# A change to a kernel

A Trainium2 kernel in raw Bass. Each change is traced through the code before it is run; then its result is given, and at the end why.

## The inputs

From the reference program:

~~~python
D_MODEL = 1024
BATCH = 1
SEQ = 128
DEPTH = 2
DEC_BATCH = 1
DEC_SEQ = 512
PAST_LEN = 128
GRID_W = 64
N_EVEN = (DEPTH + 1) // 2
N_ODD = DEPTH // 2
EPS = 1e-6
Q_BLOCK = 128
ROPE_BASE = 10000.0
B_HEADS = 8
B_KV_HEADS = 2
B_HEAD_DIM = 64
A_HEADS = 4
A_QK_DIM = 64
A_V_DIM = 128
A_CHUNK = 64
EVEN_IN = B_HEADS * B_HEAD_DIM + 2 * B_KV_HEADS * B_HEAD_DIM + A_HEADS * (2 * A_QK_DIM + 2 * A_V_DIM) + 4 * A_HEADS
EVEN_MIX = B_HEADS * B_HEAD_DIM + A_HEADS * A_V_DIM
C_HEADS = 8
C_Q_LORA = 384
C_KV_LORA = 256
C_NOPE = 64
C_ROPE = 32
C_V = 64
D_RNN = 512
RG_BLOCKS = 8
RG_BW = D_RNN // RG_BLOCKS
RG_C = 8.0
CONV_W = 4
CONV_LEFT = 2
ODD_IN = C_Q_LORA + C_KV_LORA + C_ROPE + 2 * D_RNN
ODD_MIX = C_HEADS * C_V + D_RNN
N_EXPERTS = 16
EXPERT_FF = 512
EC_CAPACITY = 2
kernel_name = 'hybrid_diffusion_prefix_step'
~~~

The reference program's inputs, by name, type and shape:

~~~text
x_prompt: float32 [1, 128, 1024]
x_sample: float32 [1, 512, 1024]
state_mlstm_C: float32 [1, 1, 2, 4, 64, 128]
state_mlstm_n: float32 [1, 1, 2, 4, 64]
state_mlstm_m: float32 [1, 1, 2, 4]
cache_gqa_k: float32 [1, 1, 128, 2, 64]
cache_gqa_v: float32 [1, 1, 128, 2, 64]
cache_mla_ckv: float32 [1, 1, 128, 256]
cache_mla_krope: float32 [1, 1, 128, 32]
state_rglru_h: float32 [1, 1, 2, 512]
c: float32 [1, 1024]
c_ctx: float32 [1024]
norm1_w: float32 [2, 1024]
norm2_w: float32 [2, 1024]
final_norm_w: float32 [1024]
ada_w: float32 [2, 1024, 6144]
ada_b: float32 [2, 6144]
ev_w_in: float32 [1, 1024, 2320]
ev_w_out: float32 [1, 1024, 1024]
gqa_q_norm: float32 [1, 64]
gqa_k_norm: float32 [1, 64]
mlstm_gate_b: float32 [1, 16]
mlstm_norm_w: float32 [1, 512]
od_w_in: float32 [1, 1024, 1696]
od_w_out: float32 [1, 1024, 1024]
mla_q_norm: float32 [1, 384]
mla_kv_norm: float32 [1, 256]
mla_w_uq: float32 [1, 384, 768]
mla_w_ukv: float32 [1, 256, 1024]
rg_conv_w: float32 [1, 4, 512]
rg_conv_b: float32 [1, 512]
rg_wa: float32 [1, 2, 8, 64, 64]
rg_ba: float32 [1, 2, 512]
rg_wx: float32 [1, 2, 8, 64, 64]
rg_bx: float32 [1, 2, 512]
rg_lambda: float32 [1, 2, 512]
router_w: float32 [2, 1024, 16]
exp_w_gate: float32 [2, 16, 1024, 512]
exp_w_up: float32 [2, 16, 1024, 512]
exp_w_down: float32 [2, 16, 512, 1024]
~~~

## The kernel

This version passes the check below. Parts that the changes do not touch are left out, as marked.

~~~python
import itertools
import math
from contextlib import ExitStack
import concourse.bass as bass
from concourse import mybir
F32 = mybir.dt.float32
F32R = mybir.dt.float32r
U32 = mybir.dt.uint32
I32 = mybir.dt.int32
BF16 = mybir.dt.bfloat16
ALU = mybir.AluOpType
ACT = mybir.ActivationFunctionType
AX = mybir.AxisListType
P = 128
D = 1024
KD = D // P
# ... lines 17 to 37 left out
NE, FF = 16, 512
CAPS, CAPP = NS * 2 // NE, NP * 2 // NE
CAP = CAPS + CAPP
FB = FF // P
# ... lines 42 to 53 left out
class Carve:
    def __init__(self, ap, at=0):
        self.ap, self.at = ap, at
    def __call__(self, *dims):
# ... lines 58 to 67 left out
        return a.rearrange(spec, **{k: v for k, v in zip(names[1:], dims[1:])})
def build(nc, A, O):
    ctx = ExitStack()
    with ctx:
# ... lines 72 to 99 left out
        psum = ctx.enter_context(nc.psum_tensor("psum", [P, 8, 512], F32))
        def bank(n, w=512):
# ... lines 102 to 147 left out
        GR = 52
# ... lines 149 to 200 left out
        def front():
            s = {n: sem("f0_" + n) for n in ("consts", "cin", "silu", "fixed", "ada", "row_act", "row_dve", "modT", "modcol", "recip", "diag", "tmp", "tmpa", "xhigh",
                                             "gb", "ssq", "root", "own", "mown", "turned", "mm", "act", "dve",
                                             "used", "rows", "stored0", "stored1", "bias0", "bias1", "xlow", "whigh", "wlow", "zero", "m0", "tabs", "late", "ones",
# ... lines 205 to 214 left out
            ROWS = 5 * KD
# ... lines 216 to 227 left out
            plan = [("rows", 0), ("xs", 0), ("modcols", 0), ("turn", 0), ("split", 0), ("xs", 1), ("apply", 0), ("turn", 1), ("unit", 0), ("xs", 2), ("apply", 1),
# ... lines 229 to 262 left out
            with nc.Block("front") as block:
                @block.sync
                def _(sp):
# ... lines 266 to 301 left out
                    for p, (c, k) in enumerate(pieces):
# ... lines 303 to 315 left out
                        if p % KD == 3 and p > KD:
                            sp.wait_ge(s["rows"], p // KD)
# ... lines 318 to 321 left out
                    sp.wait_ge(s["rows"], len(pieces) // KD)
# ... lines 323 to 332 left out
                def _(pe):
# ... lines 334 to 369 left out
                    def piece(n):
# ... lines 371 to 375 left out
                        if k == 0 and n >= 2 * KD:
                            pe.wait_ge(s["rows"], n // KD - 1)
# ... lines 378 to 445 left out
                def _(act):
# ... lines 447 to 499 left out
                    for what, n in plan:
                        if what == "rows":
# ... lines 502 to 537 left out
                def _(dve):
# ... lines 539 to 583 left out
                    def gate(step):
                        both = ((slice(0, 20), P - 1), (slice(32, GR), 0))
                        if step == 1:
                            dve.wait_ge(s["zero"], 1)
                            dve.wait_ge(s["gT"], 1)
                            for q, _ in both:
                                dve.tensor_copy(g_f[q], psum[q, 4, P:2 * P]).then_inc(s["gL"], 1)
                            for q, _ in both:
# ... lines 592 to 605 left out
                            for q, e in both:
# ... lines 607 to 616 left out
                            dve.sem_inc(s["S"], 1)
                        elif step == 3:
# ... lines 619 to 622 left out
                            for q, e in both:
# ... lines 624 to 631 left out
                            for q, e in both:
# ... lines 633 to 677 left out
                    for what, n in plan:
                        if what == "rows":
# ... lines 680 to 709 left out
                        elif what == "piece" and n % KD == KD - 1:
# ... lines 711 to 714 left out
                            dve.sem_inc(s["rows"], 1)
# ... lines 716 to 737 left out
        def mlstm():
            s = {n: sem("ml_" + n) for n in ("kw", "upd", "carry", "qw", "qt", "qc", "ow",
                                             "mask", "E", "st", "W", "inter", "out", "own", "dn", "fwd", "both", "sq", "root",
                                             "last_root", "halves", "ready", "turned", "copied", "h")}
# ... lines 742 to 763 left out
            with nc.Block("mlstm") as block:
                @block.gpsimd
                def _(pool):
# ... lines 767 to 775 left out
                    both = (slice(0, 64), slice(64, P))
                    def key_halves(g):
                        own, other = both[g], both[1 - g]
# ... lines 779 to 788 left out
                def _(pe):
# ... lines 790 to 807 left out
                    def bounds(i, d):
# ... lines 809 to 811 left out
                        pe.matmul(bank(2 + d).rearrange("p (i n) -> p i n", i=4), identb[:, :], maskb[:, d, :].unsqueeze(1).to_broadcast([P, 4, P]),
                                  start=True, stop=False, skip_group_check=True)
                        for n in range(4):
                            r, j = n // 2, n % 2
                            mm = pe.matmul(psum[:, 2 + d, n * P:(n + 1) * P], pick[0:64 + GR, 32 * d + AH * t + 2 * j + r:32 * d + AH * t + 2 * j + r + 1].to_broadcast([64 + GR, P]), nm_r[0:64 + GR, :],
                                           start=False, stop=(n == 3), skip_group_check=True)
# ... lines 818 to 827 left out
                    def from_state(i, d):
                        t = order[i]
                        for j in range(2):
                            for r in range(2):
                                pe.matmul(psum[:, 4 + 2 * d + r, j * 129:(j + 1) * 129], mq1[r * 64:r * 64 + 64, d, j, t * P:(t + 1) * P],
                                          state(d, turn_of(d, t))[r * 64:r * 64 + 64, j, :], start=(j == 0), stop=False, skip_group_check=True)
                    def from_tile(i, d):
                        t = order[i]
                        pe.wait_ge(s["W"], 2 * i + d + 1)
                        for j in range(2):
                            for r in range(2):
                                mm = pe.matmul(psum[:, 4 + 2 * d + r, j * 129:(j + 1) * 129], E[:, i % 2, d, 2 * r + j, :],
                                               values_of(t)[:, 2 * j + r, :], start=(t == PT and j == 0), stop=(j == 1), skip_group_check=True)
                        mm.then_inc(s["out"], 1)
                    def turn(n):
                        t = order[n]
                        pe.wait_ge(s["ready"], n + 1)
# ... lines 845 to 856 left out
                    for i, t in enumerate(order):
# ... lines 858 to 868 left out
                        if i:
                            pe.wait_ge(s["both"], i)
# ... lines 871 to 878 left out
                def _(act):
# ... lines 880 to 895 left out
                    def squares(i):
                        act.wait_ge(s["both"], i + 1)
# ... lines 898 to 925 left out
                def _(dve):
# ... lines 927 to 965 left out
                    def backward(i):
# ... lines 967 to 975 left out
                        ins.then_inc(s["both"], 1)
# ... lines 977 to 982 left out
                    def gated(n):
# ... lines 984 to 988 left out
                        ins.then_inc(s["ready"], 1)
# ... lines 990 to 1021 left out
        def attention(name, heads, scale, q_of, k_of, v_of, slots, tmp, extra=None, short=0):
# ... lines 1023 to 1038 left out
            def rows(u):
# ... lines 1040 to 1050 left out
            with nc.Block(name) as block:
# ... lines 1052 to 1144 left out
                def _(act):
                    if "scalar" in extra:
                        extra["scalar"](act)
                    for i in range(N + NB - 1):
# ... lines 1149 to 1155 left out
                        if i < N:
# ... lines 1157 to 1159 left out
                            act.activation(rows(i), scores(i), ACT.Exp, bias=nb[:, i % NB:i % NB + 1], scale=scale,
# ... lines 1161 to 1219 left out
        EXPERT_ORDER = [(0, 0), (1, 0)]
# ... lines 1221 to 1223 left out
        PLACE_OF = {w: m for m, w in enumerate(EXPERT_ORDER)}
# ... lines 1225 to 1228 left out
        SLOT_AT = [("ring", 4 * 4096), ("ring", 5 * 4096), ("extra", 0), ("proj", PROJ_SLOT), ("ring", 2 * 4096), ("ring", 0), ("ring", 3 * 4096), ("ring", 4096),
                   ("xT", 0), ("xT", 4096), ("hold", 0)]
        NSLOT = len(SLOT_AT)
        AT_ONCE = 4
        LAST_SLOTS = (2, 7, 3, 8)
        wraw = [nc.alloc_sbuf_tensor_at(f"wraw{i}", [P, 4096], F32, offset=place[n] + 4 * at) for i, (n, at) in enumerate(SLOT_AT)]
        PARTS = 4
        SLOT_OF = [m % NSLOT for m in range(3 * NE - 4)] + list(LAST_SLOTS)
        FREED_BY = [max([x for x in range(m) if SLOT_OF[x] == SLOT_OF[m]], default=None) for m in range(3 * NE)]
        def load_piece(sp, l, m, i, ready):
# ... lines 1239 to 1244 left out
            sp.dma_start(wraw[SLOT_OF[m]][:, i * w:(i + 1) * w], piece).then_inc(ready[SLOT_OF[m]], 16)
        def load_weights(sp, l, m, ready):
            for i in range(PARTS):
                load_piece(sp, l, m, i, ready)
        def landed(m):
            return 16 * PARTS * SLOT_OF[:m + 1].count(SLOT_OF[m])
# ... lines 1251 to 1253 left out
        PICK = projf[:, EXPERT_TOP - FB * CAP:EXPERT_TOP]
        chan = Carve(projf, 800)(5, KD)
        scale_of, shift_of = chan[:, 0:2], chan[:, 2:4]
        def out_and_route(l, early, ready, following, x_in, final_w=None):
# ... lines 1258 to 1323 left out
            ROWS, AT, ROUNDS = (B0 + NE, NE), (0, CAPS), (CAPS // 8, CAPP // 8)
# ... lines 1325 to 1328 left out
            def choose(dve, own, c):
                a, rows = aff[c], ROWS[c]
                for r in range(ROUNDS[c]):
                    at = AT[c] + 8 * r
                    v8 = vals[0:rows, at:at + 8]
                    own.link(dve.max(v8, a))
                    own.link(dve.max_index(iu[0:rows, at:at + 8], v8, a))
# ... lines 1336 to 1345 left out
            def sync_after(sp, selected):
                sp.wait_ge(s["lg"], TILES)
                sp.wait_ge(s["st"], 16 * ST)
                load_weights(sp, l, AT_ONCE + 4, ready)
                sp.wait_ge(selected, 1)
                load_weights(sp, l, AT_ONCE + 5, ready)
# ... lines 1352 to 1354 left out
                load_weights(sp, l, AT_ONCE + 6, ready)
# ... lines 1356 to 1421 left out
            then = experts(l, ready, routed, following, x_in, final_w)
            with nc.Block(f"out_{l}") as block:
                @block.sync
                def _(sp):
# ... lines 1426 to 1431 left out
                    with nc.allow_non_contiguous_dma(reason="64-byte rows"):
# ... lines 1433 to 1437 left out
                    for m in range(AT_ONCE):
                        load_weights(sp, l, m, ready)
# ... lines 1440 to 1449 left out
                    for k in range(KD):
# ... lines 1451 to 1454 left out
                        for m in range(2):
                            load_piece(sp, l, AT_ONCE + 2 * (k // PARTS) + m, k % PARTS, ready)
# ... lines 1457 to 1669 left out
        def experts(l, ready, routed, following, x_in, final_w=None):
# ... lines 1671 to 1679 left out
            xgT, hidT_even = cs(2, KD, CAP), cs(FB, CAP)
            hidT = (hidT_even, hid[:, 0:FB * CAP].rearrange("p (f c) -> p f c", c=CAP))
            sgT = sg[:, 0:FB * CAP]
            WT = 64
# ... lines 1684 to 1691 left out
            def hidden_banks(e):
                return (5, 3) if e % 2 else (2, 6)
            def down_banks(e):
                return (4, 7) if e < NE - 1 else (2, 6)
            def sync(sp):
# ... lines 1697 to 1703 left out
                for m in range(NSLOT, M):
                    sp.wait_ge(s["mm"], FREED_BY[m] + 1)
                    load_weights(sp, l, m, ready)
                if following:
                    following["sync_last"](sp, s["mm"])
                sp.wait_ge(s["mm"], PLACE_OF[1, NE - 1] + 1)
                sp.dma_start(ids[0:CAP, :], A["token_ids"].to_broadcast([CAP, NT])).then_inc(s["ids"], 16)
                if final_w:
                    sp.dma_start(projf[:, D:2 * D], A["final_norm_w"].rearrange("(a n) -> a n", a=1).to_broadcast([P, D])).then_inc(final_w, 16)
                sp.wait_ge(s["sc"], 16 * (NE - 1))
                for t in range(TILES):
                    sp.dma_start(xr[:, t, :], x_rows[t * P:(t + 1) * P, :]).then_inc(x_in[t], 16)
            def gpsimd(pool):
                def gather(e):
                    if e >= 3:
                        pool.wait_ge(s["xT"], 2 * e)
                    pool.indirect_dma_start(xg[0:CAP, e % 2, :], None, xm_rows,
                                            bass.IndirectOffsetOnAxis(ap=idx[:, e:e + 1], axis=0)).then_inc(s[f"gat{e % 2}"], 16)
                def scatter(e):
                    pool.wait_ge(s["ys"], e + 1)
                    pool.indirect_dma_start(x_rows, bass.IndirectOffsetOnAxis(ap=idx[:, e:e + 1], axis=0), ye[0:CAP, :], None,
                                            compute_op=ALU.add).then_inc(s["sc"], 16)
                routed["pool_samples"](pool)
                pool.indirect_dma_start(xg[0:CAPS, 1, :], None, xm_rows[0:NS, :],
                                        bass.IndirectOffsetOnAxis(ap=idx[0:CAPS, 1:2], axis=0)).then_inc(s["gat1"], 16)
                routed["pool_prompts"](pool)
                gather(2)
                routed["pool_rows"](pool)
                for e in range(NE):
                    if 1 <= e < NE - 2:
                        gather(e + 2)
                    if e:
                        scatter(e - 1)
                if following:
                    following["gpsimd_last"](pool)
                pool.wait_ge(s["sc"], 16 * (NE - 1))
            def tensor(pe):
                def turn_rows(e, rows):
                    for h in range(2):
                        for k in range(4):
                            mm = pe.transpose(bank(h)[:, k * CAP + rows.start:k * CAP + rows.stop], xg[rows, e % 2, 4 * h + k::KD], ident[rows, rows])
                        mm.then_inc(s["xT"], 1)
                def turn(e):
                    pe.wait_ge(s[f"gat{e % 2}"], 16 * ((e - 1) // 2 + 1))
                    pe.wait_ge(s["xca"], e + 1)
                    pe.wait_ge(s["xcd"], e + 1)
                    turn_rows(e, slice(0, CAP))
                def samples(b, xs, pair, first, last):
                    for q in range(4):
                        mm = pe.matmul(psum[quad(q, 32), b, :], xs[:, quad(q % 2, 32)], pair[q // 2], start=first, stop=last)
                    return mm
                def prompts(b, xs, pair, first, last):
                    for q in range(4):
                        mm = pe.matmul(psum[quad(q, CAPP), b, 0:QP], xs[:, CAPS:CAP], pair[q // 2][:, q % 2 * QP:(q % 2 + 1) * QP],
                                       start=first, stop=last)
                    return mm
                def first_hidden():
                    pe.wait_ge(s["selc"], 1)
                    for k in range(4):
                        mm = pe.transpose(bank(k // 2)[:, k % 2 * P:(k % 2 + 1) * P], picked_s[:, k, :], ident[:, :])
                    mm.then_inc(s["xT"], 2)
                    for m in (0, 1):
                        pe.wait_ge(ready[m], landed(m))
                    pairs = [[wraw[m][:, k * 512:(k + 1) * 512] for m in (0, 1)] for k in range(KD)]
                    for n, k in enumerate((0, 4, 1, 5, 2, 6, 3, 7)):
                        if n < 3:
                            pe.wait_ge(s["xk"], n + 1)
                        elif n == 3:
                            pe.wait_ge(s["xca"], 1)
                        elif n == 4:
                            pe.wait_ge(s["xcd"], 1)
                        if n == 2:
                            routed["tensor_chosen"](pe)
                        if n == 5:
                            routed["tensor_prompts"](pe, s["sel"])
                        if n == 7:
                            pe.wait_ge(s["selc"], 2)
                            for j in range(2):
                                mm = pe.transpose(bank(j)[:, 0:P], picked_p[:, j, :], ident[:, :])
                            mm.then_inc(s["xT"], 2)
                        samples(2, xgT[:, 0, k, :], pairs[k], n == 0, n == KD - 1)
                    pe.wait_ge(s["xca"], 2)
                    pe.wait_ge(s["xcd"], 2)
                    for k in range(KD):
                        if k == 4:
                            pe.wait_ge(s["gat1"], 16)
# ... lines 1790 to 1814 stand in the diff
                        mm = pe.transpose(bank(6)[:, f * CAP:(f + 1) * CAP], hid[0:CAP, f * P:(f + 1) * P], ident[0:CAP, 0:CAP])
                    mm.then_inc(s["hT"], 1)
                def down(e):
                    m = PLACE_OF[2, e]
                    if e:
                        pe.wait_ge(s["hid"], e + 1)
                    else:
                        pe.wait_ge(s["hs"], 4)
                    if 0 < e < NE - 1:
                        pe.wait_ge(s["ys"], e)
                    pe.wait_ge(ready[SLOT_OF[m]], landed(m))
                    b, bp = down_banks(e)
                    for f in range(FB):
                        pair = [wraw[SLOT_OF[m]][:, f * D + c * 512:f * D + (c + 1) * 512] for c in range(2)]
                        samples(b, hidT[e % 2][:, f, :], pair, f == 0, f == FB - 1)
                        mm = prompts(bp, hidT[e % 2][:, f, :], pair, f == 0, f == FB - 1)
                    mm.then_inc(s["mm"], 1)
                routed["tensor_choice"](pe, s["sel"])
                first_hidden()
                for e in range(1, NE):
                    into_hidden(e, 0)
                    if e == 1:
                        turn_first_hidden()
                    elif e < NE - 1:
                        turn(e + 1)
                    into_hidden(e, 1)
                    if e == 1:
                        turn(2)
                    down(e - 1)
                if following:
                    following["tensor_last"](pe)
                down(NE - 1)
                keep_busy(pe, 30 if following else 18, 5)
            def scalar(act):
                def modulate(e, conds):
                    for k in range(4):
                        for c in conds:
                            lo, hi = ((0, CAPS), (CAPS, CAP))[c]
                            ins = act.activation(xgT[:, e % 2, k, lo:hi], bank(0)[:, k * CAP + lo:k * CAP + hi], ACT.Identity,
                                                 scale=scale_of[:, c, k:k + 1], bias=shift_of[:, c, k:k + 1])
                    ins.then_inc(s["xca"], 1)
                def modulate_picked(k):
                    return act.activation(xgT[:, 0, k, 0:CAPS], bank(0)[:, k % 4 * P + k // 4 * CAPS:k % 4 * P + (k // 4 + 1) * CAPS], ACT.Identity,
                                          scale=scale_of[:, 0, k:k + 1], bias=shift_of[:, 0, k:k + 1])
                def modulate_prompts(k):
                    return act.activation(xgT[:, :, k, CAPS:CAP], bank(0)[:, 16 * k:16 * k + 2 * CAPP].rearrange("p (e n) -> p e n", e=2), ACT.Identity,
                                          scale=scale_of[:, 1, k:k + 1], bias=shift_of[:, 1, k:k + 1])
                def turned_rows(e):
                    act.wait_ge(s["xT"], 2 * e + 3)
                    if e >= 2:
                        act.wait_ge(s["mm"], PLACE_OF[1, e - 2] + 1)
                    modulate(e, (0, 1) if e > 1 else (0,))
                def turned_first_hidden():
# ... lines 1868 to 1874 stand in the diff
                    act.wait_ge(s["mm"], PLACE_OF[1, 0] + 1)
                    b, bp = FIRST_BANKS
                    act.activation(sg[S2, 0:FF], psum[0:CAPS, b, :], ACT.Silu).then_inc(s["hs"], 1)
                    for q in range(2):
                        act.activation(sg[quad(2 + q, CAPP), FF:FF + QP], psum[quad(q, CAPP), bp, 0:QP], ACT.Silu).then_inc(s["hs"], 1)
                routed["scalar_prompts"](act)
                act.wait_ge(s["sel"], 1)
                act.activation(picked_s, bank(1).rearrange("p (k d) -> p k d", k=4), ACT.Copy).then_inc(s["selc"], 1)
                act.wait_ge(s["xT"], 2)
                for k in (0, 4, 1):
                    modulate_picked(k).then_inc(s["xk"], 1)
                modulate_picked(5).then_inc(s["xca"], 1)
                act.wait_ge(s["sel"], 2)
                act.activation(picked_p, bank(3)[:, 0:256].rearrange("p (k d) -> p k d", k=2), ACT.Copy).then_inc(s["selc"], 1)
                act.wait_ge(s["xT"], 4)
                for k in (0, 2, 4):
                    modulate_prompts(k)
                modulate_prompts(6).then_inc(s["xca"], 1)
                turned_rows(1)
                gate_first_hidden()
                turned_first_hidden()
                for e in range(1, NE):
                    if e + 1 < NE:
                        turned_rows(e + 1)
                    gate_hidden(e)
                def result_high(c):
                    part = slice(c * 512, (c + 1) * 512)
                    act.wait_ge(s["last"], 3 * (c + 1))
                    act.activation(y_high[0:CAP, part], y_last[0:CAP, part], ACT.Copy).then_inc(s["lasthigh"], 1)
                if following:
                    following["scalar_last"](act, s["mm"], result_high)
                else:
                    for c in range(2):
                        result_high(c)
            def vector(dve, own):
                def modulate(e, conds):
                    for k in range(4, KD):
                        for c in conds:
                            lo, hi = ((0, CAPS), (CAPS, CAP))[c]
                            at = (k - 4) * CAP
                            ins = dve.tensor_scalar(xgT[:, e % 2, k, lo:hi], bank(1)[:, at + lo:at + hi], scale_of[:, c, k:k + 1], shift_of[:, c, k:k + 1],
                                                    ALU.mult, ALU.add)
                    ins.then_inc(s["xcd"], 1)
                def modulate_picked(k):
                    return dve.tensor_scalar(xgT[:, 0, k, 0:CAPS], bank(1)[:, (k % 4 - 2) * P + k // 4 * CAPS:(k % 4 - 2) * P + (k // 4 + 1) * CAPS], scale_of[:, 0, k:k + 1], shift_of[:, 0, k:k + 1],
                                             ALU.mult, ALU.add)
                def modulate_prompts(k):
                    return dve.tensor_scalar(xgT[:, :, k, CAPS:CAP], bank(1)[:, 16 * (k - 1):16 * (k - 1) + 2 * CAPP].rearrange("p (e n) -> p e n", e=2),
                                             scale_of[:, 1, k:k + 1], shift_of[:, 1, k:k + 1], ALU.mult, ALU.add)
                def turned_rows(e):
                    dve.wait_ge(s["xT"], 2 * e + 4)
                    if e >= 2:
                        dve.wait_ge(s["mm"], PLACE_OF[1, e - 2] + 1)
                    modulate(e, (0, 1) if e > 1 else (0,))
                def hidden(e):
                    if e == 1:
                        dve.wait_ge(s["hT"], 1)
# ... lines 1932 to 1937 stand in the diff
                    dve.wait_ge(s["hs"], 1)
                    b, bp = FIRST_BANKS
                    dve.tensor_tensor(hid[0:CAPS, :], sg[S2, 0:FF], psum[S2, b, :], ALU.mult)
                    dve.wait_ge(s["hs"], 3)
                    for q in range(2):
                        ins = dve.tensor_tensor(hid[CAPS:CAP, q * QP:(q + 1) * QP], sg[quad(2 + q, CAPP), FF:FF + QP], psum[quad(2 + q, CAPP), bp, 0:QP], ALU.mult)
                    ins.then_inc(s["hid"], 1)
                def weigh_sample(e, y, c):
                    rows = slice(c * CAPS, (c + 1) * CAPS)
                    return dve.scalar_tensor_tensor(out=y[0:CAPS, c * 512:(c + 1) * 512], in0=psum[rows, down_banks(e)[0], :], scalar=gd[rows, 0, e:e + 1], in1=g2s[rows, :],
                                                    op0=ALU.mult, op1=ALU.mult)
                def weigh_prompt(e, y, q):
                    rows = quad(q, CAPP)
                    return dve.scalar_tensor_tensor(out=y[CAPS:CAP, q * QP:(q + 1) * QP], in0=psum[rows, down_banks(e)[1], 0:QP],
                                                    scalar=gd[rows, 1, e:e + 1], in1=g2p[rows, :], op0=ALU.mult, op1=ALU.mult)
                def weigh(e):
                    dve.wait_ge(s["mm"], PLACE_OF[2, e] + 1)
                    if e:
                        dve.wait_ge(s["sc"], 16 * e)
                    else:
                        dve.wait_ge(s["g2"], 16 * 6)
                        dve.wait_ge(s["copies"], 6)
                    for c in range(2):
                        weigh_sample(e, ye, c)
                    for q in range(4):
                        ins = weigh_prompt(e, ye, q)
                    ins.then_inc(s["ys"], 1)
                routed["vector_choice"](dve, own)
                dve.wait_ge(s["xT"], 2)
                for k in (2, 6, 3):
                    modulate_picked(k)
                modulate_picked(7).then_inc(s["xcd"], 1)
                routed["vector_chosen"](dve)
                dve.wait_ge(s["xT"], 4)
                for k in (1, 3, 5):
                    modulate_prompts(k)
                modulate_prompts(7).then_inc(s["xcd"], 1)
                for c in range(2):
                    dve.tensor_copy(gd[c * CAPS:(c + 1) * CAPS, 0, :], gate[0:CAPS, :]).then_inc(s["copies"], 1)
                for q in range(4):
                    dve.tensor_copy(gd[quad(q, CAPP), 1, :], gate[CAPS:CAP, :]).then_inc(s["copies"], 1)
                turned_rows(1)
                first_hidden()
                for e in range(1, NE):
                    if e + 1 < NE:
                        turned_rows(e + 1)
                    hidden(e)
                    weigh(e - 1)
                dve.tensor_copy(idf[0:CAP, :], idx[:, NE - 1:NE]).then_inc(s["copies"], 1)
                if following:
                    following["vector_before"](dve)
                dve.wait_ge(s["ids"], 16)
                dve.wait_ge(s["copies"], 7)
                dve.tensor_scalar(pick_last[0:CAP, :], ids[0:CAP, :], idf[0:CAP, :], None, ALU.is_equal)
                dve.wait_ge(s["mm"], M)
                for c in range(2):
                    for q in (2 * c, 2 * c + 1):
                        weigh_prompt(NE - 1, y_last, q).then_inc(s["last"], 1)
                    weigh_sample(NE - 1, y_last, c).then_inc(s["last"], 1)
                for c in range(2):
                    part = slice(c * 512, (c + 1) * 512)
                    dve.wait_ge(s["lasthigh"], c + 1)
                    dve.tensor_tensor(y_low[0:CAP, part], y_last[0:CAP, part], y_high[0:CAP, part], ALU.subtract)
                if following:
                    following["vector_after"](dve)
            return {"sync": sync, "gpsimd": gpsimd, "tensor": tensor, "scalar": scalar, "vector": vector}
        pc = Carve(projf)
        po = pc(TILES, ODD_TOK)
        XL = NT + 7
        XS, XPR = 2, NS + 5
        CW, CP = XPR + NP - XS + 1, XPR - XS
        xp = pc(4, XL)
        xg = pc(4, NT)
        rgbd_at = pc.at
        rgbd = pc(16, P)
        xc = [pc(CW)] + [xp[:, f, 0:CW] for f in range(3)]
        tabs_c, kr_rows = pc(ST, 2, CROPE), pc(CROPE)
        rgbd_low = Carve(proj_r, rgbd_at)(16, P)
        wkv = rgbd.rearrange("p a n -> p (a n)")
        wkn, wvc = (wkv[:, i * 1024:(i + 1) * 1024].rearrange("p (k n) -> p k n", k=2) for i in range(2))
# ... lines 2018 to 2036 left out
        ROWS = [("rg_conv_w", 16), ("rg_conv_b", 4), ("rg_ba", 8), ("rg_bx", 8), ("rg_lambda", 8), ("state_rglru_h", 8)]
        NROW = 5 * KD + sum(c for _, c in ROWS)
        row_at = dict(zip([nm for nm, _ in ROWS], itertools.accumulate([5 * KD] + [c for _, c in ROWS])))
# ... lines 2040 to 2051 left out
        def odd_weight(i):
# ... lines 2053 to 2056 left out
            else:
                pieces = [ring_r[:, at:at + (b - a) * n].rearrange("p (k n) -> p k n", n=n) for (a, b), at in zip(parts, high_at)]
            columns = [x[:, k, :] for x, (a, b) in zip(pieces, parts) for k in range(b - a)]
            return (cube(ringf, raw_at, n), list(zip(parts, pieces)), cube(ring_r, raw_at, n),
                    A["od_w_in"][0, :, c:c + n].rearrange("(k p) n -> p k n", p=P), columns)
        odd_w = [odd_weight(i) for i in range(len(ODD_CUTS))]
        def odd_ahead():
            s = {n: sem("n1a_" + n) for n in ("rows", "turnrows", "par", "own", "whigh", "w0", "w1", "w2")}
            def sync_first(sp):
                for cond in range(2):
                    sp.dma_start(prow[2 * KD * cond:2 * KD * (cond + 1), :], mod_rows[1, cond, 0:2 * D].rearrange("(k p) -> k p", p=P)).then_inc(s["rows"], 16)
                sp.dma_start(prow[4 * KD:5 * KD, :], A["norm1_w"][1].rearrange("(k p) -> k p", p=P)).then_inc(s["rows"], 16)
                for nm, c in ROWS:
                    a = A[nm]
                    names = {3: "a b (f p) -> (a b f) p", 2: "a (f p) -> (a f) p", 4: "a b c (f p) -> (a b c f) p"}[len(a.shape)]
                    sp.dma_start(prow[row_at[nm]:row_at[nm] + c, :], a.rearrange(names, p=P)).then_inc(s["rows"], 16)
# ... lines 2073 to 2076 left out
            def tensor_last(pe):
                pe.wait_ge(s["rows"], 16 * 9)
# ... lines 2079 to 2109 left out
        def odd_front(x_in):
# ... lines 2111 to 2163 left out
            with nc.Block("odd_front") as block:
# ... lines 2165 to 2610 left out
                def _(pool):
# ... lines 2612 to 2617 left out
                    for n in range(8):
                        pool.wait_ge(s["sg"], 2 * n + 2)
                        for (lo, w), at in zip(SPANS, (0, CP)):
# ... lines 2621 to 2712 left out
        ready = expert_semaphores(0)
        x_in = [sem(f"x1_in{t}") for t in range(TILES)]
        out_and_route(0, early, ready, odd_ahead(), x_in)
# ... lines 2716 to 2723 left out
        ready = expert_semaphores(1)
        x_in = [sem(f"x2_in{t}") for t in range(TILES)]
        final_w = sem("f_w")
        out_and_route(1, early, ready, None, x_in, final_w)
# ... lines 2728 to 2773 left out
~~~

## The check

Each version is built for the chip and then run in the instruction-level simulator with its race detector on. The run must end, and the outputs must be finite and agree with the reference within bounds. A version can fail by a data race, a semaphore race, a deadlock, NaN or inf, wrong values, a read of memory that it has not written, or a refusal by the build. The simulator fills memory that was never written with NaN and refuses most reads of bytes that still belong to an earlier tile. The race detector takes semaphore waits and drains, with what follows from them, as order. Queue order serves between TensorE's matmuls and transposes, except in the row-tile case below; on another engine it does not order a compute instruction's write after an earlier compute instruction's read, whatever the distance. It also counts as data races, when nothing orders them, two engines on one PSUM bank and 32-partition quadrant, reads included; two matmuls from different row tiles of one tiling mode into one bank and quadrant; and two Pool instructions in which different Q7 cores both read or both write the same 16 partitions, the cores being counted from each operand's start partition. A wait on an engine's compute instruction covers its earlier compute instructions. Most reads of SBUF or PSUM bytes last written under another tensor's name are refused, padding included.

## Change 1, to the kernel above

~~~diff
--- before.py
+++ after.py
@@ -1790,25 +1790,21 @@
                             turn_rows(1, slice(0, CAPS))
                         mm = prompts(4, xgT[:, 0, k, :], pairs[k], k == 0, k == KD - 1)
                     mm.then_inc(s["mm"], 2)
-                def into_hidden(e, h):
-                    both = (PLACE_OF[0, e], PLACE_OF[1, e])
-                    if h == 0:
+                def into_hidden(e, n):
+                    m, b = PLACE_OF[n, e], hidden_banks(e)[n]
+                    if n == 0:
                         pe.wait_ge(s["xca"], e + 2)
                         pe.wait_ge(s["xcd"], e + 2)
                         if e >= 2:
                             pe.wait_ge(s["hid"], e - 1)
-                        for m in both:
-                            pe.wait_ge(ready[SLOT_OF[m]], landed(m))
-                    for k in range(4 * h, 4 * h + 4):
-                        rows = xgT[:, e % 2, k, :]
-                        for m, b in zip(both, hidden_banks(e)):
-                            for f in range(FB):
-                                for c in range(0, P, WT):
-                                    at = k * 512 + f * P + c
-                                    mm = pe.matmul(psum[c:c + WT, b, f * CAP:(f + 1) * CAP], wraw[SLOT_OF[m]][:, at:at + WT], rows,
-                                                   start=(k == 0 and f == 0), stop=(k == KD - 1), skip_group_check=True)
-                    if h:
-                        mm.then_inc(s["mm"], 2)
+                    pe.wait_ge(ready[SLOT_OF[m]], landed(m))
+                    for k in range(KD):
+                        for f in range(FB):
+                            for c in range(0, P, WT):
+                                at = k * 512 + f * P + c
+                                mm = pe.matmul(psum[c:c + WT, b, f * CAP:(f + 1) * CAP], wraw[SLOT_OF[m]][:, at:at + WT], xgT[:, e % 2, k, :],
+                                               start=(k == 0 and f == 0), stop=(k == KD - 1), skip_group_check=True)
+                    mm.then_inc(s["mm"], 1)
                 def turn_first_hidden():
                     pe.wait_ge(s["hid"], 1)
                     for f in range(FB):
@@ -1868,7 +1864,7 @@
                     act.wait_ge(s["hT"], 1)
                     act.activation(hidT[0], bank(6)[:, 0:FB * CAP].rearrange("p (k c) -> p k c", k=FB), ACT.Copy).then_inc(s["hs"], 1)
                 def gate_hidden(e):
-                    act.wait_ge(s["mm"], PLACE_OF[1, e] + 1)
+                    act.wait_ge(s["mm"], PLACE_OF[0, e] + 1)
                     act.wait_ge(s["hid"], e)
                     act.activation(sgT, bank(hidden_banks(e)[0], FB * CAP), ACT.Silu).then_inc(s["hs"], 1)
                 def gate_first_hidden():
@@ -1932,6 +1928,7 @@
                     else:
                         dve.wait_ge(s["mm"], PLACE_OF[2, e - 2] + 1)
                     dve.wait_ge(s["hs"], 4 + e)
+                    dve.wait_ge(s["mm"], PLACE_OF[1, e] + 1)
                     dve.tensor_tensor(hidT[e % 2], sgT.rearrange("p (f c) -> p f c", c=CAP), bank(hidden_banks(e)[1], FB * CAP).rearrange("p (f c) -> p f c", c=CAP),
                                       ALU.mult).then_inc(s["hid"], 1)
                 def first_hidden():
~~~

### Trace

1. The hunks, in order.
 - `into_hidden(e, h)` becomes `into_hidden(e, n)`. The old form ran half the k range over both the gate matrix and the up matrix; the new form runs all 8 k over one matrix `n`. It touches `wraw`, `xgT[:, e % 2]`, PSUM banks `hidden_banks(e)[n]` and the semaphores `ready`, `xca`, `xcd`, `hid`, `mm`. The increment of `mm` goes from 2 after the second call to 1 after each call.
 - `gate_hidden(e)` waits on `mm` at `PLACE_OF[0, e] + 1` instead of `PLACE_OF[1, e] + 1`, then reads the gate bank and writes `sgT`.
 - vector `hidden(e)` gains `dve.wait_ge(s["mm"], PLACE_OF[1, e] + 1)` before it reads the up bank.

2. Values of `mm`. The start of `EXPERT_ORDER` is `[(0, 0), (1, 0)]` and its remaining lines are left out. The issue order on TensorE is first hidden (+2), then for each e the pair, then `down(e - 1)`. Since the passing waits use PLACE + 1 as a count, the places that fit are (0,e) = 3e-1, (1,e) = 3e, (2,e-1) = 3e+1, with (2,15) = 47.
 New counts: after the first hidden `mm` = 2. For e = 1, n = 0 gives 3 = PLACE_OF[0,1] + 1, n = 1 gives 4 = PLACE_OF[1,1] + 1, and `down(0)` gives 5. For e = 8: 24, 25, 26. For e = 15: 45, 46, 47, then `down(15)` gives 48 = M. Totals are unchanged, so every old wait is still reachable. Only TensorE increments `mm`, and the skill's TensorE page says matmuls complete in program order, so no two increments can meet a wait in a different order.

3. Accumulation. Does the new loop break a group? `start=(k == 0 and f == 0)` fires once for each c (0 and 64) in bank b. The Trainium skill's PSUM page says that a first matmul clears the bank's bits on the quadrants it writes. For c = 0 these are partitions 0-63, for c = 64 partitions 64-127, so the two do not clear each other. At k = 0, f = 1..3 find clear bits and overwrite disjoint columns `f * CAP`; k = 1..7 add. One bank is now finished before the other begins. Between the two calls come transposes into banks 0 and 1 (`turn`) or bank 6 (`turn_first_hidden`, e = 1, where the hidden banks are 5 and 3). No open group lies in those banks, so the sums hold.

4. Gate bank read early. `gate_hidden(e)` now can run while TensorE still issues the n = 1 matmuls. For odd e ScalarE reads bank 5 while TensorE writes bank 3; for even e it is bank 2 against bank 6. In between `turn(e + 1)` writes banks 0 and 1. Is the gate bank complete at that point? `mm` = 3e comes from the last gate matmul (k = 7, f = 3, c = 64), and that wait covers the earlier ones. Different banks do not collide. VectorE at that time reads bank 1 in `turned_rows`, or banks 4 and 7 in `weigh`, none of them 5 or 2. This overlap is clean.

5. Bank reuse across experts. At e = 3, n = 0 writes bank 5 again after `pe.wait_ge(s["hid"], e - 1)`, that is hid >= 2. The increments of `hid` are 1 from `first_hidden` and e + 1 from `hidden(e)`, so 2 means `hidden(1)` finished, and that waited `hs` 5 from `gate_hidden(1)`. Both banks 5 and 3 are therefore free, and n = 1 follows on the same queue. At e = 2, bank 2 needs hid >= 1; bank 6 was read by the copy in `turned_first_hidden`, whose increment makes `hs` 4, and `down(0)` waited `hs` 4 before e = 2 began. At e = 1, bank 3 held `picked_p`'s source, covered by `selc` 2. At e = 15, `down(15)` uses banks 2 and 6 after hid >= 16, past every reader for e = 14.

6. `sgT`. Can the earlier gate write overtake a reader? `act.wait_ge(s["hid"], e)` still stands, and hid = e means `hidden(e - 1)` has read `sgT`. Closed by that line.

7. The up bank on VectorE. `hs` >= 4 + e no longer implies that the up matmuls ended, which would race on the up bank. The added `dve.wait_ge(s["mm"], PLACE_OF[1, e] + 1)` stands directly before the `tensor_tensor`: for e = 1 it wants 4, for e = 8 it wants 25, for e = 15 it wants 46, each after n = 1's final matmul. The hazard is real in kind and that line removes it. The operands are unchanged: one PSUM input, one SBUF input.

8. `xgT` lifetime. n = 1 now reads k = 0..3 after `turn(e + 1)`. Could half `e % 2` be overwritten? `turned_rows(e + 1)` writes the other half, and waits `PLACE_OF[1, e - 1] + 1`, the last read of that half. `turned_rows(e + 2)` writes this half only after `PLACE_OF[1, e] + 1`, so after n = 1, on ScalarE and on VectorE alike. ScalarE's weaker wait in `gate_hidden` was not what held it back.

9. Weights. Each call waits its own `ready[SLOT_OF[m]]` at `landed(m)`. Refill waits `FREED_BY[m] + 1`: m = 13 reuses slot 2, freed by m = 2 = (0,1), at mm >= 3. In the new code that comes before the up pass, but n = 0 has by then read all 8 k of slot 2, and n = 1 reads slot 3. At the end m = 44 in slot 2 waits 36, whose x = 35 = (0,12), wholly consumed by its own call. The ready counts stay separate, because a refill starts only after the matmuls that followed the wait.

10. Deadlock. TensorE between n = 0 and n = 1 waits for `gat` of e + 1 and `xca`, `xcd` >= e + 2. The latter two were already met by n = 0. The gather of e + 1 follows `scatter(e - 3)`, which needs `ys` from `weigh(e - 3)` and `down(e - 3)`, issued in iteration e - 2. At e = 1 `turn_first_hidden` wants hid 1: `first_hidden` needs `mm` >= 2 through `hs`, and that is already there. VectorE's new wait needs n = 1, which needs only weights; `down(e - 1)` needs hid >= e, from `hidden(e - 1)`. At e = 16 - 1 there is no `turn`. No cycle forms.

11. The tail. `scalar_last`, `sync_last` and `tensor_last` are partly left out. ScalarE now enters `scalar_last` having waited only `mm` 45 rather than 46. The function receives `s["mm"]` itself, and its body is not printed, so nothing can be concluded against it. `result_high` waits `last`, which follows `mm` M. `keep_busy(..., 5)` comes after `down(15)`'s hid >= 16, hence after the reads for e = 15.

12. Weighing. No printed line leaves a read or write unordered. The riskiest new access is VectorE's read of the up bank after a gate signal that no longer covers it; `dve.wait_ge(s["mm"], PLACE_OF[1, e] + 1)` closes it. What remains is the unseen tail code that might have leaned on the old ScalarE wait. The forecast is a pass.

Verdict before the run: it passes the check (chance of passing: 88 in 100).

### Result

The version passed the check.

## Why change 1 passed

A near version failed with a data race:

~~~text
PsumBankConflict: PSUM bank conflict (core 0): DVE READ(psum) and the earlier PE WRITE(psum) both use PSUM bank 6, partitions 0-31, and nothing orders them: the earlier instruction is PE instruction #2297 and engine DVE is only synchronized with PE instructions through #2252.
Prior Instruction I-5247 :  PE Matmult out=[dt.float32@psum_set+3232:[[4096, 64], [1, 80]]] in=[dt.float32@proj_set+4752:[[11620, 128], [1, 80]], dt.float32@wraw6_64_set+2816:[[4096, 128], [1, 64]]] start_tensor_calc=False stop_tensor_calc=False tile_size=(128, 64) tile_position=(0, 0) 
[cut]
~~~

From that version to this one:

~~~diff
--- before.py
+++ after.py
@@ -1929,4 +1929,5 @@
                         dve.wait_ge(s["mm"], PLACE_OF[2, e - 2] + 1)
                     dve.wait_ge(s["hs"], 4 + e)
+                    dve.wait_ge(s["mm"], PLACE_OF[1, e] + 1)
                     dve.tensor_tensor(hidT[e % 2], sgT.rearrange("p (f c) -> p f c", c=CAP), bank(hidden_banks(e)[1], FB * CAP).rearrange("p (f c) -> p f c", c=CAP),
                                       ALU.mult).then_inc(s["hid"], 1)
~~~

The weak place is VectorE's read of the up bank in `hidden(e)`. In the passing kernel, `gate_hidden` waited `PLACE_OF[1, e] + 1`, so `hs` also vouched for the up matmuls. After the change it waits only `PLACE_OF[0, e] + 1`, and the up pass is still to come.

`dve.wait_ge(s["mm"], PLACE_OF[1, e] + 1)` restores that order. The near version lacks only this line.

Its message fits e = 2. Output offset 3232 is 6 * 512 + 160: bank 6, f = 2. Weight offset 2816 is 5 * 512 + 2 * 128: k = 5, f = 2, c = 0, the 45th matmul of the up pass. Slot 6 is `PLACE_OF[1, 2]`. The covered instruction, #2252, lies 45 earlier. That is likely the last transpose of `turn(3)`, which `turned_rows(3)` awaits through `xT` 10. The message as printed, which is cut, does not show the VectorE instruction; the `tensor_tensor` in `hidden(2)` is the likely one.

The rule is in the message and in the Trainium skill's PSUM page: two engines on one bank and quadrant need an order. The skill reports wrong data and an error for such a collision on trn2. No chip run of either version is shown.

The trace in hindsight. The forecast was right. Step 7 decided it: it names the lost cover of `hs` and the added wait, with correct counts 4, 25 and 46. Recounting `mm`, the refills of slot 2 (m = 13 after 2, m = 44 after 35), `hid` and the gather order agrees with the code. No step of it fails in its conclusion; steps 4 and 8 place `turn(e + 1)` between the two passes, which does not hold at e = 1, where `turn_first_hidden` stands there and `turn(2)` follows the up pass. Step 7 works out no failing expert; the near run points to e = 2 on bank 6. At e = 1, `turned_rows(2)` waits for `turn(2)`, issued after the up pass, so that trip was covered anyway. Step 11 left the unprinted `scalar_last` open; the pass settles that doubt for the simulator only. Step 2 inferred the places from waits, since part of `EXPERT_ORDER` is left out; slot 6 in the message agrees.

To carry over. When a matmul pass over two banks is split and one engine's wait is weakened to the first bank, check every engine that relied on that signal for the second bank, and find its own wait on the second pass.
